# A change to a kernel

A Trainium2 kernel in raw Bass. Each change is traced through the code before it is run; then its result is given, and at the end why.

## The inputs

From the reference program:

~~~python
D_MODEL = 1024
BATCH = 1
SEQ = 1024
DEPTH = 1
DEC_BATCH = 8
DEC_SEQ = 1
PAST_LEN = 8192
PAGE_SIZE = 128
D_MIX = D_MODEL
D_A = D_MIX // 2
HEAD_A = 64
H_A = D_A // HEAD_A
LORA_W = 64
LORA_A = 64
LORA_G = 128
P_A = 3 * D_A + LORA_W + LORA_A + LORA_G
A_SPLITS = [D_A, 2 * D_A, 3 * D_A, 3 * D_A + LORA_W, 3 * D_A + LORA_W + LORA_A]
D_C = D_MIX - D_A
G_C = 8
HEAD_C = D_C // G_C
CHUNK = 128
P_C = 2 * D_C
P_TOTAL = P_A + P_C
N_KEYS = 128
N_EXPERTS = N_KEYS * N_KEYS
PEER_HEADS = 8
PEER_TOPK = 16
D_KEY = 256
D_HALF = D_KEY // 2
PEER_BLOCK = 128
D_PLE = 256
RMS_EPS = 1e-6
LN_EPS = 1e-5
GN_EPS = 64e-5
kernel_name = 'rwkv7_chunkgmlp_peer_hybrid_step'
~~~

The reference program's inputs, by name, type and shape:

~~~text
x_prompt: float32 [1, 1024, 1024]
x_sample: float32 [8, 1, 1024]
state_wkv: float32 [1, 8, 8, 64, 64]
state_shift: float32 [1, 8, 1792]
p_prompt: float32 [1, 1, 1024, 256]
p_sample: float32 [1, 8, 1, 256]
norm_mix_g: float32 [1, 1024]
w_in: float32 [1, 1024, 2816]
shift_mu: float32 [1, 1792]
rwkv_w0: float32 [1, 512]
rwkv_w2: float32 [1, 64, 512]
rwkv_a0: float32 [1, 512]
rwkv_a2: float32 [1, 64, 512]
rwkv_g2: float32 [1, 128, 512]
rwkv_k_k: float32 [1, 512]
rwkv_k_a: float32 [1, 512]
rwkv_r_k: float32 [1, 8, 64]
rwkv_ln_g: float32 [1, 512]
rwkv_ln_b: float32 [1, 512]
cmlp_ln_g: float32 [1, 512]
cmlp_ln_b: float32 [1, 512]
cmlp_ws: float32 [1, 8, 128, 128]
cmlp_bs: float32 [1, 8, 128]
w_out: float32 [1, 1024, 1024]
norm_ffn_g: float32 [1, 1024]
peer_wq: float32 [1, 1024, 2048]
peer_subkeys: float32 [1, 2, 128, 128]
peer_u: float32 [1, 16384, 1024]
peer_v: float32 [1, 16384, 1024]
norm_ple_g: float32 [1, 1024]
ple_w: float32 [1, 256, 1024]
ple_gate_w: float32 [1, 1024, 1024]
norm_final_g: float32 [1024]
~~~

## The kernel

This version passes the check below. Parts that the changes do not touch are left out, as marked.

~~~python
from contextlib import ExitStack
import math
import concourse.bass as bass
from concourse import mybir
F32 = mybir.dt.float32
U32 = mybir.dt.uint32
I32 = mybir.dt.int32
ALU = mybir.AluOpType
ACT = mybir.ActivationFunctionType
AX = mybir.AxisListType
P = 128
D = 1024
KT = D // P
T_PROMPT = 1024
NB = T_PROMPT // P
NS = 8
DA = 512
H = 8
HD = 64
PA = 1792
CH = 64
TOPK = 16
NK = 128
HK = H * TOPK
WC = 256
LEVELS = 6
NU, NV = 8, 8
# ... lines 28 to 44 left out
    return (i - 1) * PER_BLOCK[who] + sum(len(who(m)) for m in range(n)) + sum(e <= j for e in who(n))
TAIL_STAGES = ["t_sum", "t_norm", "t_turn", "t_xT"] + [f"gate{c}" for c in range(5)] + ["y_norm", "y"]
NORM = lambda name: [f"{name}_{part}" for part in ("mean", "var", "root", "scale")]
HALF_STAGES = lambda g: (
    [f"h{g}_{part}" for part in ("turn", "products", "TT", "TI")]
    + [f"h{g}_{part}{m}" for m in range(1, LEVELS) for part in ("merge", "update")]
# ... lines 51 to 57 stand in the diff
    + ["cand"] + [f"ctop{h}" for h in range(H)] + ["soft"]
    + [f"digit{half}{part}" for half in range(2) for part in "abc"] + ["expert"]
)
HALF = lambda g: {
    3 * g: [f"aT{g}", f"rT{g}", f"MakT{g}"] + [f"TXt{g}{m}" for m in range(1, LEVELS)] + [f"SR{g}0", f"dS{g}1"],
# ... lines 63 to 66 left out
TAIL_USES = {
    0: ["t_xT0", "gate0", "gate2"], 1: ["t_xT1", "gate1", "gate3"], 2: ["ple0"], 3: ["ple1"], 4: ["t_pT"], 5: [],
}
_IN = {b: [f"xT{b}"] + [f"win{c}" for c in range(11) if c % 2 == b] for b in (0, 1)}
_OUT = {b: [f"zT{b}"] + [f"wout{c}" for c in range(4) if c % 2 == b] + [f"x2T{b}"] for b in (0, 1)}
_Q = {2 + b: [f"q{h}" for h in range(H) if h % 2 == b] for b in (0, 1)}
_Q |= {4 + b: [f"sc{h}" for h in range(H) if h % 2 == b] for b in (0, 1)}
FRONT_USES = {
# ... lines 75 to 78 left out
    4: ["w_lora", "cum"] + HALF(1)[4] + _Q[4],
    5: ["a_lora", "pl"] + HALF(1)[5] + _Q[5],
}
SAMPLE_USES = {
    0: _IN[0] + _OUT[0], 1: _IN[1] + _OUT[1], 2: _Q[2], 3: ["loraT", "g_lora"] + _Q[3],
    4: ["w_lora"] + _Q[4], 5: ["a_lora"] + _Q[5] + ["eT"],
# ... lines 85 to 97 stand in the diff
    if name[0] == "h" and name[1].isdigit():
        name = "h" + name[2:]
    if name.startswith("digit"):
        name = "digit" + name[-1]
    return STAGE_WEIGHTS[name] if name in STAGE_WEIGHTS else STAGE_WEIGHTS[name.rstrip("0123456789")]
def uses_before(i, name, setup, tail, front, sample):
    if not isinstance(i, int):
        return (len(front) + len(tail)) * i + (len(setup) - 2 * len(tail) + (tail + front).index(name))
    here = (tail if i >= 2 else []) + (front if i < NB else sample if i == NB else [])
    before = len(setup) + len(front) * min(i, NB) + (len(sample) if i > NB else 0) + len(tail) * max(i - 2, 0)
    return before + here.index(name)
def build(nc, a, outs):
    y_prompt, y_sample, wkv_prompt, shift_prompt, wkv_sample, shift_sample, chunk_v = outs
    flat = lambda ap: ap.rearrange("a b d -> (a b) d")
    x_dram = {"p": flat(a["x_prompt"]), "s": flat(a["x_sample"])}
# ... lines 113 to 117 left out
    x1_s = scratch("x1_s", (T_PROMPT + NS, D))
    feat_s = scratch("feat_s", (6, NS, DA))
    ysamp_s = scratch("ysamp_s", (NS, DA))
    xn2_s = scratch("xn2_s", (NS, D))
    ctx = ExitStack()
    with ctx:
        sb = lambda name, shape, dt=F32: ctx.enter_context(nc.sbuf_tensor(name, shape, dt))
        sems = {}
        def sig(name):
            if name not in sems:
                sems[name] = ctx.enter_context(nc.semaphore(name))
            return sems[name]
        bank = [ctx.enter_context(nc.psum_tensor(f"bank{k}", [P, 512], F32)) for k in range(6)]
        acc = [ctx.enter_context(nc.psum_tensor(f"peer_acc{k}", [P, 512], F32)) for k in range(2)]
# ... lines 132 to 153 left out
        vring = sb("vring", [P, NV, D])
        idx_c = sb("idx_c", [P, NI, UNIT], U32)
        x = sb("x", [P, D])
        xT = sb("xT", [P, KT, P])
        z = sb("z", [P, D])
        uv = sb("uv", [P, D])
        xn2 = z
# ... lines 161 to 163 left out
        ft = sb("ft", [P, 4, 512])
# ... lines 165 to 167 left out
        ST = sb("ST", [64, H, HD])
        PL = sb("PL", [64, H, 2])
        st = sb("st", [P, 64])
        eps = sb("eps", [P, 3])
# ... lines 172 to 178 left out
        gate = sb("gate", [P, HK])
# ... lines 180 to 192 left out
        F_LW, F_A, F_G, F_KK, F_KH, F_PC, F_PI, F_PX = range(8)
# ... lines 194 to 198 left out
        col = lambda ap, k: ap[:, 512 * k:512 * k + 512]
# ... lines 200 to 210 left out
        def settle(eng):
            eng.sem_inc(sig("settled_" + eng_name[id(eng)]), 1)
# ... lines 213 to 224 left out
        def count(i, use):
            b = bank_of(i, use)
            return b, (0 if use.startswith("s_") else seq(i, b, use))
        def take(pe, i, use):
            b, n = count(i, use)
            wait_pos(pe, sig(f"bank{b}_read"), n)
            return bank[b]
        def filled(i, use, ins):
            ins.then_inc(sig(f"bank{count(i, use)[0]}_filled"), 1)
        def see(eng, i, use):
            b, n = count(i, use)
            eng.wait_ge(sig(f"bank{b}_filled"), n + 1)
            return bank[b]
        def has_read(i, use, ins):
            ins.then_inc(sig(f"bank{count(i, use)[0]}_read"), 1)
        def after_read(eng, i, use):
            b, n = count(i, use)
            eng.wait_ge(sig(f"bank{b}_read"), n + 1)
# ... lines 243 to 254 left out
        def load_w(sp, i, name):
            b, n = wseq(i, name)
            for half in range(2):
                wait_pos(sp, sig(f"w{b}{half}_used"), n)
                if not isinstance(n, int):
# ... lines 260 to 263 left out
                else:
                    c = int(name.lstrip("abcdefghijklmnopqrstuvwxyz"))
                    w = {"win": "w_in", "wout": "w_out", "wq": "peer_wq", "gate": "ple_gate_w"}[name.rstrip("0123456789")]
# ... lines 267 to 274 left out
        def rows(i):
            return "s" if isinstance(i, int) and i == NB else "p"
        def tok(i, ap):
            if rows(i) == "s":
                return ap[0:NS, :]
            return ap[i * P:(i + 1) * P, :] if isinstance(i, int) else ap[bass.ds(i * P, P), :]
        def bc(ap, shape, axis):
            return ap.unsqueeze(axis).to_broadcast(shape)
        def by_turns(first, second):
# ... lines 284 to 290 stand in the diff
            at = next(program, None)
            for name in stages:
                while at == name:
                    at = next(program, None)
                yield
            assert at is None, at
# ... lines 297 to 305 stand in the diff
                if has_peer:
# ... lines 307 to 315 stand in the diff
                    finish(i)
            iteration(0, False, False)
            iteration(1, False, True)
            with eng.Fori(2, NB) as i:
                iteration(i, True, True)
            iteration(NB, True, True)
            handoff(NB + 1)
            if eng is not nc.tensor:
                peer_sample()
            for _ in play(tail(NB + 1), TAIL_STAGES):
# ... lines 326 to 328 left out
            for _ in play(tail(NB + 2), TAIL_STAGES):
# ... lines 330 to 336 left out
        def _(sp):
            eng_name[id(sp)] = "sp"
            def hold(s, value):
                sp.wait_ge(s, value)
                if not isinstance(value, int):
                    settle(sp)
            s_par = sig("params_loaded")
            sp.dma_start(w2[:, :], a["rwkv_w2"][0]).then_inc(s_par, 16)
            sp.dma_start(a2[:, :], a["rwkv_a2"][0]).then_inc(s_par, 16)
            sp.dma_start(g2[:, :], a["rwkv_g2"][0]).then_inc(s_par, 16)
            sp.dma_start(ws00[:, :], a["cmlp_ws"][0, :, 0, 0:1].rearrange("g a -> a g").partition_broadcast(NS).rearrange("p a g -> p (a g)"),
                         allow_slow_non_contiguous=True).then_inc(s_par, 16)
            sp.dma_start(bs00[:, :], a["cmlp_bs"][0, :, 0:1].rearrange("g a -> a g").partition_broadcast(NS).rearrange("p a g -> p (a g)"),
                         allow_slow_non_contiguous=True).then_inc(s_par, 16)
            sp.dma_start(ft[:, 0:2, 0:P], a["peer_subkeys"][0].rearrange("c n d -> n c d")).then_inc(sig("raw_loaded"), 16)
            sp.dma_start(pa[:, 0:H * P].rearrange("p (g j) -> p g j", g=H), a["cmlp_ws"][0].rearrange("g i j -> i g j")).then_inc(sig("raw_loaded"), 16)
            sp.dma_start(vring[0:KT, 0, 0:P], a["norm_mix_g"][0].rearrange("(k p) -> k p", p=P)).then_inc(sig("raw_loaded"), 16)
            sp.dma_start(vring[0:KT, 0, P:2 * P], a["norm_ple_g"][0].rearrange("(k p) -> k p", p=P)).then_inc(sig("raw_loaded"), 16)
            sp.dma_start(vring[0:KT, 0, 2 * P:3 * P], a["cmlp_bs"][0]).then_inc(sig("raw_loaded"), 16)
            for nm in bcast_names:
                src = a[nm][0].rearrange("h d -> (h d)") if nm == "rwkv_r_k" else a[nm][0]
                sp.dma_start(par[nm][:, :], src.partition_broadcast(P)).then_inc(s_par, 16)
            hold(sig("zero_row"), 1)
# ... lines 360 to 371 stand in the diff
                if not isinstance(i, int) or i >= 2:
                    hold(sig("y_stored"), 16 * (i - 1))
                wait_pos(sp, sig("topk_done"), i)
                sp.dma_start(mu, a["shift_mu"][0].partition_broadcast(P)).then_inc(sig("mu_loaded"), 16)
                hold(sig("proj_ready"), i + 1)
                if rows(i) == "p":
                    sp.dma_start(proj_s[1 + i * P:1 + (i + 1) * P, :] if isinstance(i, int) else proj_s[bass.ds(i * P + 1, P), :], pa[:, :]).then_inc(sig("proj_stored"), 16)
                    load_w(sp, i, "win9")
                    hold(sig("proj_stored"), 16 * i + 16)
                    if isinstance(i, int) and i == 0:
                        hold(sig("zero_stored"), 16)
                    sp.dma_start(xm[:, :], tok(i, proj_s)).then_inc(sig("prev_loaded"), 16)
# ... lines 384 to 388 left out
                if rows(i) == "s":
                    hold(sig("vn_ready"), i + 1)
                    sp.dma_start(chunk_v[0].rearrange("b s d -> (b s) d"), uv[0:NS, DA:D]).then_inc(sig("out_stored"), 16)
                if rows(i) == "s":
                    hold(sig("sfeat_ready"), 1)
                    for k, src in enumerate((xm[0:NS, 0:DA], feat[0:NS, F_KH, :], xm[0:NS, 2 * DA:3 * DA], feat[0:NS, F_PC, :], feat[0:NS, F_KK, :], feat[0:NS, F_A, :])):
                        sp.dma_start(feat_s[k], src).then_inc(sig("sfeat_stored"), 16)
                    hold(sig("sfeat_stored"), 96)
                    sp.dma_start(ms[0:64, 0, 0:384].rearrange("p (k d) -> p k d", k=6), feat_s.rearrange("k b (h d) -> (b h) k d", h=H)).then_inc(sig("sfeat_loaded"), 16)
                    for v4 in range(4):
                        if v4:
                            hold(sig("swkv_used"), v4)
                        sp.dma_start(ft[0:64, 0:2, :].rearrange("p a n -> p (a n)"), a["state_wkv"][0, :, :, 16 * v4:16 * v4 + 16, :].rearrange("b h v k -> (b h) (v k)")).then_inc(sig("swkv_loaded"), 16)
                        hold(sig("swkv_new"), v4 + 1)
                        sp.dma_start(wkv_sample[0, :, :, 16 * v4:16 * v4 + 16, :].rearrange("b h v k -> (b h) (v k)"), ft[0:64, 0:2, :].rearrange("p a n -> p (a n)")).then_inc(sig("swkv_stored"), 16)
                        hold(sig("swkv_stored"), 16 * v4 + 16)
                        sp.sem_inc(sig("swkv_used"), 1)
                    sp.dma_start(ysamp_s.rearrange("b (h d) -> (b h) d", h=H), ms[0:64, 1, 0:64]).then_inc(sig("sy_stored"), 16)
                    hold(sig("sy_stored"), 16)
                    sp.dma_start(yv[0:NS, :], ysamp_s).then_inc(sig("sy_loaded"), 16)
                hold(sig("wkv_done"), i + 1)
                load_w(sp, i, "wout0")
                load_w(sp, i, "wout1")
                sp.dma_start(x[0:n, :], tok(i, x_dram[rows(i)])).then_inc(sig("xres_loaded"), 16)
# ... lines 413 to 416 left out
                hold(sig("gain_free"), i + 1)
                sp.dma_start(gain, a["norm_ffn_g"][0].partition_broadcast(P)).then_inc(sig("gain_loaded"), 16)
                hold(sig("x1_ready"), i + 1)
                sp.dma_start(x1_s[T_PROMPT:T_PROMPT + NS, :] if rows(i) == "s" else tok(i, x1_s), x[0:n, :]).then_inc(sig("x1_stored"), 16)
                for h in range(2, H):
                    load_w(sp, i, f"wq{h}")
                if rows(i) == "s":
                    hold(sig("xn2_ready"), i + 1)
                    sp.dma_start(xn2_s, xn2[0:NS, :]).then_inc(sig("sxn2_stored"), 16)
                hold(sig("x1_stored"), 16 * i + 16)
                hold(sig("x_norm_done"), i + 1)
                yield
            def tail(i):
                j = i - 2
                sample = isinstance(i, int) and j == NB
                n = NS if sample else P
                load_w(sp, i, "ple")
                load_w(sp, i, "gate0")
                src = x1_s[T_PROMPT:T_PROMPT + NS, :] if sample else tok(j, x1_s)
                sp.dma_start(x[0:n, :], src).then_inc(sig("x1_loaded"), 16)
                sp.dma_start(gain, a["norm_final_g"].partition_broadcast(P)).then_inc(sig("fgain_loaded"), 16)
# ... lines 438 to 450 stand in the diff
                    hold(sig("y_stored"), 16 * j + 16)
                yield
            def peer_sample():
                hold(sig("sxn2_stored"), 16)
                hold(sig("vpe_used"), NB * PER_BLOCK[pe_experts])
                hold(sig("vve_used"), NB * PER_BLOCK[ve_experts])
                for t in range(NS):
                    sp.dma_start(vring[:, t, :], xn2_s[t].partition_broadcast(P)).then_inc(sig(f"sxt{t}_loaded"), 16)
            drive(front, tail, lambda i, n, j: None, lambda i: None, lambda i: None, peer_sample, sp)
            sp.dma_start(shift_prompt[0], proj_s[T_PROMPT:T_PROMPT + 1, :]).then_inc(sig("out_stored"), 16)
            hold(sig("wkv_rows"), 1)
            sp.dma_start(wkv_prompt[0, 0].rearrange("h v k -> v h k"), ms[0:64, 0, :].rearrange("v (h k) -> v h k", h=H)).then_inc(sig("out_stored"), 16)
            hold(sig("out_stored"), 16 * 4)
        @block.gpsimd
        def _(gp):
            eng_name[id(gp)] = "gp"
            steps = [0]
            def link(ins):
                steps[0] += 1
                ins.then_inc(sig("gp_step"), 1)
                gp.wait_ge(sig("gp_step"), steps[0])
# ... lines 472 to 474 left out
            gp.sem_inc(sig("zero_row"), 1)
# ... lines 476 to 501 left out
            gp.sem_inc(sig("consts_ready"), 1)
# ... lines 503 to 520 left out
            def gather_v(i, n, j):
# ... lines 522 to 528 left out
                gp.indirect_dma_start(vring[:, s, :], None, peer_v, bass.IndirectOffsetOnAxis(ap=idx_c[:, n % NI, j:j + 1], axis=0)).then_inc(sig(f"v{s}_full"), 16)
# ... lines 530 to 541 left out
            def peer_sample():
                gp.wait_ge(sig("handed"), NB + 1)
                for t in range(NS):
                    gp.indirect_dma_start(uring[:, t, :], None, peer_u, bass.IndirectOffsetOnAxis(ap=sidx[:, t:t + 1], axis=0)).then_inc(sig(f"u{t}_full"), 16)
                for t in range(NS):
                    gp.wait_ge(sig("sxt_used"), t + 1)
                    gp.indirect_dma_start(vring[:, t, :], None, peer_v, bass.IndirectOffsetOnAxis(ap=sidx[:, t:t + 1], axis=0)).then_inc(sig(f"v{t}_full"), 16)
# ... lines 549 to 553 left out
        def _(pe):
            eng_name[id(pe)] = "pe"
            mm = nc.tensor.matmul
            def turn(out, in_):
                n = in_.shape[0]
                return nc.tensor.transpose(out, in_, ident[0:n, 0:n])
            pe.wait_ge(sig("consts_ready"), 1)
            pe.wait_ge(sig("raw_loaded"), 16 * 5)
            for c in range(2):
                last = turn(bank[0][:, c * P:(c + 1) * P], ft[:, c, 0:P])
            filled(0, "s_sk", last)
            for g in range(H):
                last = turn(bank[1 + g // 4][:, (g % 4) * P:(g % 4 + 1) * P], pa[:, g * P:(g + 1) * P])
                if g % 4 == 3:
                    filled(0, f"s_ws{g // 4}", last)
            for k in range(3):
                last = turn(bank[3][:, k * KT:(k + 1) * KT], vring[0:KT, 0, k * P:(k + 1) * P])
            filled(0, "s_vec", last)
            pe.wait_ge(sig("params_loaded"), 16 * (5 + len(bcast_names)))
            def turn_rows(i, use, src, n):
                for half in range(2):
                    b = take(pe, i, f"{use}{half}")
                    settle(pe)
                    for k in range(4):
                        last = turn(b[:, k * n:(k + 1) * n], src[0:n, (4 * half + k) * P:(4 * half + k + 1) * P])
                    filled(i, f"{use}{half}", last)
            def stream(i, name, n):
                b = take(pe, i, name)
                settle(pe)
                for half in range(2):
                    w, used = wchunk(pe, i, name, half)
                    w = w.rearrange("p (k n) -> p k n", k=KT)
                    for k in range(half * KT // 2, (half + 1) * KT // 2):
                        last = mm(b[0:n, 0:WC], xT[:, k, 0:n], w[:, k, :], start=(k == 0), stop=(k == KT - 1))
                    if half == 0:
                        last.then_inc(used, 1)
                filled(i, name, last)
                pe.wait_ge(sig(f"bank{bank_of(i, name)}_filled"), count(i, name)[1] + 1)
                pe.sem_inc(used, 1)
            def heads4(i, use, fn, g):
                b = take(pe, i, use)
                settle(pe)
                for h in range(4):
                    last = fn(b, h, 4 * g + h)
                filled(i, use, last)
            def front(i):
# ... lines 600 to 602 left out
                pe.wait_ge(sig("xn_ready"), i + 1)
# ... lines 604 to 616 left out
                last = turn(b[:, 2 * P:2 * P + n], xm[0:n, 3 * DA + 128:PA])
# ... lines 618 to 623 left out
                if prompt:
                    yield "kk"
                    pe.wait_ge(sig("vn_ready"), i + 1)
                    b = take(pe, i, "spatial")
                    settle(pe)
                    for g in range(H):
                        last = mm(b[:, g * HD:(g + 1) * HD], wsT[:, g, :], uv[:, DA + g * HD:DA + (g + 1) * HD], start=True, stop=True)
# ... lines 631 to 638 left out
                    for h in range(H):
                        last = mm(b[0:64, 2 * h:2 * h + 2], feat[:, F_LW, h * HD:(h + 1) * HD], chunk_of[:, :], start=True, stop=True)
# ... lines 641 to 654 left out
                for h in range(H + 1):
# ... lines 656 to 659 left out
                    if h < H:
                        b = take(pe, i, f"q{h}")
                        settle(pe)
                        for c in range(2):
                            w, used = wchunk(pe, i, f"wq{h}", c)
                            w = w.rearrange("p (c k n) -> p c k n", c=2, k=KT)
                            for k in range(KT):
                                last = mm(b[:, c * P:c * P + n], w[:, c, k, :], xT[:, k, 0:n], start=(k == 0), stop=(k == KT - 1))
                            if c == 0:
                                last.then_inc(used, 1)
                        filled(i, f"q{h}", last)
                        pe.wait_ge(sig(f"bank{bank_of(i, f'q{h}')}_filled"), count(i, f"q{h}")[1] + 1)
                        pe.sem_inc(used, 1)
# ... lines 673 to 680 left out
            def keys(i, h, n):
# ... lines 682 to 684 left out
                for c in range(2):
                    last = mm(b[0:n, c * NK:(c + 1) * NK], query(h)[:, c, 0:n], skT[:, c, :], start=True, stop=True)
                filled(i, f"sc{h}", last)
            def half(i, g):
# ... lines 689 to 694 left out
                A, B, K, R = hatsT[g]
# ... lines 696 to 726 left out
                for q in range(2):
# ... lines 728 to 735 left out
                    for h in range(4):
                        last = mm(hv(b, 4 + h), hd(R, h), ST[:, 4 * g + h, :], start=True, stop=True)
# ... lines 738 to 743 left out
                    for h in range(4):
                        hh = 4 * g + h
                        mm(hv(b, h)[0:64, :], hv(feat[:, F_A, :], hh), hv(SMg[:, 2 + q, :], h), start=True, stop=False)
                        last = mm(hv(b, h)[0:64, :], hv(feat[:, F_PI, :], hh), hv(feat[:, V0 if q == 0 else V1, :], hh), start=False, stop=True)
# ... lines 748 to 751 left out
                for h in range(4):
# ... lines 753 to 755 left out
                    last = mm(hv(b, h), hd(MrkT[g], h), hv(v, hh), start=False, stop=True)
                filled(i, f"Y{g}", last)
            def tail(i):
                j = i - 2
                n = NS if isinstance(i, int) and j == NB else P
                yield "t_norm"
                pe.wait_ge(sig("p_loaded"), 16 * j + 16)
                b = take(pe, i, "t_pT")
                settle(pe)
                turn(b[:, 0:n], ptile[0:n, 0:P])
                filled(i, "t_pT", turn(b[:, P:P + n], ptile[0:n, P:2 * P]))
                after_read(pe, i, "t_pT")
                w, used0 = wchunk(pe, i, "ple", 0)
                w, used1 = wchunk(pe, i, "ple", 1)
                w = w.rearrange("p (k n) -> p k n", k=2)
                for c in range(2):
                    b = take(pe, i, f"ple{c}")
                    settle(pe)
                    for k in range(2):
                        last = mm(b[0:n, :], loraT[:, k, 0:n], w[:, k, c * 512:(c + 1) * 512], start=(k == 0), stop=(k == 1))
                    filled(i, f"ple{c}", last)
                pe.wait_ge(sig("bank3_filled"), count(i, "ple1")[1] + 1)
                pe.sem_inc(used0, 1)
                pe.sem_inc(used1, 1)
                yield "t_turn"
                pe.wait_ge(sig("t_xn_ready"), j + 1)
                turn_rows(i, "t_xT", z, n)
                for c in range(4):
                    yield f"gate{c}"
                    if c == 0:
                        after_read(pe, i, "t_xT0")
                        after_read(pe, i, "t_xT1")
                    stream(i, f"gate{c}", n)
            def sum_v(i, n, j):
# ... lines 790 to 793 left out
                for c in range(2):
                    last = mm(acc[c][:, :], dg[:, n % 2, at, :], vring[:, s, c * 512:(c + 1) * 512],
                              start=(n + at == 0), stop=(n == UNITS - 1 and j == pe_experts(n)[-1]))
                last.then_inc(sig("vpe_used"), 1)
# ... lines 798 to 808 left out
            def peer_sample():
                pe.wait_ge(sig("acc_read"), NB)
                pe.wait_ge(sig("diag_ready"), NB * UNITS + 1)
                for t in range(NS):
                    pe.wait_ge(sig(f"v{t}_full"), 16 * (NB * (UNITS // 2) + 1))
                    for c in range(2):
                        last = mm(acc[c][0:NS, :], sdg[:, t, :], vring[:, t, c * 512:(c + 1) * 512], start=(t == 0), stop=(t == NS - 1))
                last.then_inc(sig("sample_summed"), 1)
            drive(front, tail, expert, finish, lambda i: None, peer_sample, pe)
            pe.wait_ge(sig("ST0_ready"), NB * 2 + 1)
            pe.wait_ge(sig("ST1_ready"), NB * 2 + 1)
            pe.wait_ge(sig("bank1_read"), count(NB + 2, "gate3")[1] + 1)
            for h in range(H):
                last = turn(bank[1][0:64, h * HD:(h + 1) * HD], ST[:, h, :])
            last.then_inc(sig("wkv_turned"), 1)
        @block.scalar
        def _(act):
            eng_name[id(act)] = "act"
            steps = [0]
            def fn(out, in_, f, **kw):
                return nc.scalar.activation(out, in_, f, **kw)
            def link(ins):
                steps[0] += 1
                ins.then_inc(sig("act_step"), 1)
                act.wait_ge(sig("act_step"), steps[0])
# ... lines 834 to 837 left out
                    act.sem_clear(sig("act_step"))
                steps[0] = 0
            def evac(i, use, dst, cols, parts=P, f=ACT.Copy, **kw):
                b = see(act, i, use)
                has_read(i, use, fn(dst, b[0:parts, 0:cols], f, **kw))
            act.wait_ge(sig("consts_ready"), 1)
            def sqrt_of(i, name, src, dst, **kw):
# ... lines 845 to 851 stand in the diff
                prompt = rows(i) == "p"
# ... lines 853 to 862 stand in the diff
                        wait_pos(act, sig("gain_used"), i)
                        if not isinstance(i, int) or i >= 2:
                            act.wait_ge(sig("y_ready"), i - 1)
                    if c < 7:
                        evac(i, f"win{c}", pa[0:n, c * WC:(c + 1) * WC], WC, n)
                    else:
                        evac(i, f"win{c}", uv[0:n, (c - 7) * WC:(c - 6) * WC], WC, n, ACT.Gelu)
                    if c == 6:
                        act.wait_ge(sig("bank0_read"), count(i, "win6")[1] + 1)
                        act.wait_ge(sig("bank1_read"), count(i, "win5")[1] + 1)
                        act.sem_inc(sig("proj_ready"), 1)
# ... lines 874 to 881 stand in the diff
                fn(xm[0:n, 3 * DA + 128:PA], xm[0:n, 3 * DA + 128:PA], ACT.Sigmoid).then_inc(sig("lora_in"), 1)
# ... lines 883 to 888 stand in the diff
                act.wait_ge(sig("az_ready"), i + 1)
                fn(feat[0:n, F_A, :], feat[0:n, F_A, :], ACT.Sigmoid).then_inc(sig("a_sig"), 1)
                evac(i, "g_lora", feat[0:n, F_G, :], DA, n)
                yield "kk"
                sqrt_of(i + 1, "kk", st[0:n, 32:40], st[0:n, 40:48])
                yield "cum"
                if prompt:
                    act.wait_ge(sig("cex_ready"), i + 1)
                    b = see(act, i, "cum")
                    link(fn(feat[:, F_PC, :], b[:, :], ACT.Exp))
                    has_read(i, "cum", fn(feat[:, F_PI, :], b[:, :], ACT.Exp, scale=-1.0))
                    link(fn(feat[:, F_PX, :], feat[:, F_PX, :], ACT.Exp))
                    b = see(act, i, "pl")
                    has_read(i, "pl", fn(PL[:, :, :].rearrange("p h q -> p (h q)"), b[0:64, 0:2 * H], ACT.Exp))
                    act.wait_ge(sig("bank4_read"), count(i, "cum")[1] + 1)
                    act.sem_inc(sig("exps_ready"), 1)
                    yield "masked_v"
                    act.wait_ge(sig("hats_ready"), i + 1)
                    fn(feat[0:64, V0, :], xm[0:64, 2 * DA:3 * DA], ACT.Copy)
                    fn(feat[64:128, V1, :], xm[64:128, 2 * DA:3 * DA], ACT.Copy).then_inc(sig("v01_ready"), 1)
                    yield from by_turns(half(i, 0), half(i, 1))
                else:
                    act.wait_ge(sig("lw_ready"), i + 1)
                    fn(feat[0:n, F_PC, :], feat[0:n, F_LW, :], ACT.Exp).then_inc(sig("exps_ready"), 1)
                yield "gn_root"
                sqrt_of(i + 1, "gn", st[0:n, 16:24], st[0:n, 24:32], scale=1.0 / HD, bias=eps[0:n, 2:3])
                yield "gn_gate"
                for k in range(2):
                    b = see(act, i, f"zT{k}")
                    has_read(i, f"zT{k}", fn(xT[:, 4 * k:4 * k + 4, 0:n], b[:, 0:4 * n].rearrange("p (k t) -> p k t", k=4), ACT.Copy))
                yield "norm2"
# ... lines 920 to 934 left out
                fn(gate[0:n, :], cv[0:n, :], ACT.Exp).then_inc(sig("cv_exp"), 1)
# ... lines 936 to 948 left out
            def tail(i):
                j = i - 2
                n = NS if isinstance(i, int) and j == NB else P
                yield "t_norm"
                act.wait_ge(sig("x2_ready"), j + 1)
                rms_root("n3", n, 6)
                b = see(act, i, "t_pT")
                has_read(i, "t_pT", fn(loraT[:, 0:2, 0:n], b[:, 0:2 * P].rearrange("p (k t) -> p k t", k=2)[:, :, 0:n], ACT.Copy))
                evac(i, "ple0", uv[0:n, 0:512], 512, n)
                evac(i, "ple1", uv[0:n, 512:1024], 512, n)
                yield "t_turn"
                act.wait_ge(sig("n3_rs"), j + 1)
                fn(z[0:n, :], x[0:n, :], ACT.Copy, scale=st[0:n, 8:9]).then_inc(sig("t_xn_ready"), 1)
                for c in range(4):
                    yield f"gate{c}"
                    evac(i, f"gate{c}", xn_gate(c)[0:n, :], WC, n, ACT.Sigmoid)
                yield "y_norm"
                act.wait_ge(sig("x3_ready"), j + 1)
                rms_root("n4", n, 9)
                restart()
            def expert(i, n, j):
                if j == 0 and n:
                    diagonals(i, n - 1)
                if j == UNIT - 1:
                    act.wait_ge(sig("u_used"), (i - 1) * HK + (n + 1) * UNIT)
                    fn(pg[:, n % 2, :], ph[:, n % 2, :], ACT.Gelu).then_inc(sig("gelu_ready"), 1)
            def diagonals(i, n):
# ... lines 976 to 978 left out
                for at, j in enumerate(pe_experts(n)):
                    last = fn(dg[:, n % 2, at, :], ident[:, :], ACT.Copy, scale=pact[:, n % 2, j:j + 1])
                last.then_inc(sig("diag_ready"), 1)
            def peer_sample():
                act.wait_ge(sig("sxt_used"), NS)
                fn(pg[:, :, :].rearrange("p a b -> p (a b)"), ph[:, :, :].rearrange("p a b -> p (a b)"), ACT.Gelu).then_inc(sig("gelu_ready"), 1)
            drive(front, tail, expert, lambda i: diagonals(i, UNITS - 1), lambda i: None, peer_sample, act)
            act.wait_ge(sig("wkv_turned"), 1)
            fn(ms[0:64, 0, :], bank[1][0:64, :], ACT.Copy).then_inc(sig("wkv_rows"), 1)
        @block.vector
        def _(ve):
# ... lines 990 to 992 left out
            def link(ins):
                steps[0] += 1
                ins.then_inc(sig("ve_step"), 1)
                ve.wait_ge(sig("ve_step"), steps[0])
# ... lines 997 to 1016 left out
            ve.sem_inc(sig("ST0_ready"), 1)
            ve.sem_inc(sig("ST1_ready"), 1)
            link(v.memset(sm[:, 2:4, :], 0.0))
            restart()
            def root_to_scale(name, i, n, col):
                ve.wait_ge(sig(name + "_root"), i)
                return v.reciprocal(st[0:n, col + 2:col + 3], st[0:n, col + 1:col + 2])
            def group_norm(name, i, n, src, dst, g, b):
                s3 = lambda ap: ap.rearrange("p (h d) -> p h d", h=H)
                yield f"{name}_mean"
                if name == "ln":
                    ve.wait_ge(sig("uv_ready"), i)
                elif isinstance(i, int) and i == NB + 1:
                    ve.wait_ge(sig("sy_loaded"), 16)
                link(v.tensor_reduce(st[0:n, 48:56], s3(src), AX.X, ALU.add))
                link(v.tensor_scalar(st[0:n, 48:56], st[0:n, 48:56], 1.0 / HD, None, ALU.mult))
                link(tt(s3(dst), s3(src), bc(st[0:n, 48:56], [n, H, HD], 2), ALU.subtract))
                yield f"{name}_var"
                link(tt(scr(0)[0:n, :], dst, dst, ALU.mult))
                v.tensor_reduce(st[0:n, 16:24], s3(scr(0)[0:n, :]), AX.X, ALU.add).then_inc(sig(name + "_var"), 1)
                yield f"{name}_scale"
                ve.wait_ge(sig(name + "_root"), i)
                link(v.reciprocal(st[0:n, 24:32], st[0:n, 24:32]))
                link(tt(s3(dst), s3(dst), bc(st[0:n, 24:32], [n, H, HD], 2), ALU.mult))
                link(tt(dst, dst, par[g][0:n, :], ALU.mult))
                link(tt(dst, dst, par[b][0:n, :], ALU.add))
            def front(i):
                n = NS if rows(i) == "s" else P
                prompt = rows(i) == "p"
                f = lambda k: feat[0:n, k, :]
                r, k_, v_ = (xm[0:n, c * DA:(c + 1) * DA] for c in range(3))
                s3 = lambda ap: ap.rearrange("p (h d) -> p h d", h=H)
                yield "turn"
                root_to_scale("n1", i + 1, n, 0).then_inc(sig("n1_rs"), 1)
                yield "xT"
                for k in range(2):
# ... lines 1053 to 1060 stand in the diff
                link(tt(xm[0:n, :], xm[0:n, :], pa[0:n, :], ALU.subtract))
                yield "shift1"
                ve.wait_ge(sig("mu_loaded"), 16 * i + 16)
# ... lines 1064 to 1069 stand in the diff
                has_read(i, "w_lora", tt(f(F_LW), b[0:n, :], par["rwkv_w0"][0:n, :], ALU.add))
                after_read(ve, i, "w_lora")
                ve.sem_inc(sig("wz_ready"), 1)
                b = see(ve, i, "a_lora")
                has_read(i, "a_lora", tt(f(F_A), b[0:n, :], par["rwkv_a0"][0:n, :], ALU.add))
                after_read(ve, i, "a_lora")
                ve.sem_inc(sig("az_ready"), 1)
                yield "kk"
                link(tt(f(F_KK), k_, par["rwkv_k_k"][0:n, :], ALU.mult))
                link(tt(scr(0)[0:n, :], f(F_KK), f(F_KK), ALU.mult))
                v.tensor_reduce(st[0:n, 32:40], s3(scr(0)[0:n, :]), AX.X, ALU.add).then_inc(sig("kk_var"), 1)
                yield "gmlp"
                ve.wait_ge(sig("w_sig"), i + 1)
                v.tensor_scalar(f(F_LW), f(F_LW), -math.exp(-0.5), None, ALU.mult).then_inc(sig("lw_ready"), 1)
                if prompt:
                    b = see(ve, i, "spatial")
                    has_read(i, "spatial", tt(s3(scr(1)), s3(b[:, :]), bc(vecs[:, KO, :], [P, H, HD], 2), ALU.add))
                    after_read(ve, i, "spatial")
                else:
                    link(tt(s3(scr(1)[0:n, :]), s3(uv[0:n, DA:D]), bc(ws00[:, :], [n, H, HD], 2), ALU.mult))
                    link(tt(s3(scr(1)[0:n, :]), s3(scr(1)[0:n, :]), bc(bs00[:, :], [n, H, HD], 2), ALU.add))
                link(tt(z[0:n, DA:D], uv[0:n, 0:DA], scr(1)[0:n, :], ALU.mult))
                yield "key"
# ... lines 1093 to 1096 left out
                yield "bonus"
                link(tt(scr(0)[0:n, :], r, f(F_KH), ALU.mult))
                link(tt(scr(0)[0:n, :], scr(0)[0:n, :], par["rwkv_r_k"][0:n, :], ALU.mult))
                link(v.tensor_reduce(st[0:n, 56:64], s3(scr(0)[0:n, :]), AX.X, ALU.add))
                yield "kk_norm"
# ... lines 1102 to 1124 left out
                else:
                    ve.wait_ge(sig("exps_ready"), i + 1)
                    ve.sem_inc(sig("sfeat_ready"), 1)
                    yield from sample_step()
                ve.sem_inc(sig("wkv_done"), 1)
# ... lines 1130 to 1135 left out
                tt(z[0:n, 0:DA], yv[0:n, :], f(F_G), ALU.mult).then_inc(sig("z_ready"), 1)
                ve.sem_inc(sig("gain_free"), 1)
# ... lines 1138 to 1145 left out
                ve.sem_inc(sig("x1_ready"), 1)
# ... lines 1147 to 1149 left out
                stt(xn2[0:n, :], x[0:n, :], st[0:n, 5:6], gain[0:n, :], ALU.mult, ALU.mult).then_inc(sig("xn2_ready"), 1)
                ve.wait_ge(sig("xn2_ready"), i + 1)
                ve.sem_inc(sig("gain_used"), 1)
                ve.sem_inc(sig("x_norm_done"), 1)
# ... lines 1154 to 1162 left out
                cand = sc_all[0:n, :].rearrange("p (h a b) -> p h a b", h=H, a=TOPK)
# ... lines 1164 to 1172 left out
                tt(c3(cv[0:n, :]), c3(cv[0:n, :]), bc(st[0:n, 48:56], [n, H, TOPK], 2), ALU.subtract).then_inc(sig("cv_ready"), 1)
# ... lines 1174 to 1196 left out
                ve.sem_inc(sig("topk_done"), 1)
# ... lines 1198 to 1226 left out
            def half(i, g):
# ... lines 1228 to 1264 left out
                for q in range(2):
# ... lines 1266 to 1276 left out
                    tt(STg, STg, bc(PL[:, 4 * g:4 * g + 4, q], [64, 4, HD], 2), ALU.mult).then_inc(sig(f"ST{g}_ready"), 1)
# ... lines 1278 to 1281 left out
            def handoff(i):
                if not isinstance(i, int) or 0 < i <= NB:
                    v.tensor_copy(pgate[:, :], gate[:, :])
                    v.tensor_copy(px[:, :], xn2[:, :]).then_inc(sig("handed"), 1)
                    ve.wait_ge(sig("handed"), i)
                elif i == NB + 1:
# ... lines 1288 to 1291 left out
                    ve.sem_inc(sig("handed"), 1)
            def take_sums(i):
# ... lines 1294 to 1306 left out
                ve.sem_inc(sig("x2_ready"), 1)
                ve.sem_inc(sig("acc_read"), 1)
            def tail(i):
                j = i - 2
                n = NS if isinstance(i, int) and j == NB else P
                yield "t_sum"
                take_sums(i)
                yield "t_turn"
                root_to_scale("n3", j + 1, n, 6).then_inc(sig("n3_rs"), 1)
                yield "t_xT"
                for k in range(2):
                    b = see(ve, i, f"t_xT{k}")
                    has_read(i, f"t_xT{k}", tt(xT[:, 4 * k:4 * k + 4, 0:n], b[:, 0:4 * n].rearrange("p (k t) -> p k t", k=4),
                                               bc(vecs[:, KN, 4 * k:4 * k + 4], [P, 4, n], 2), ALU.mult))
                for c in range(4):
                    yield f"gate{c + 1}"
                    if c == 0:
                        after_read(ve, i, "ple1")
                    after_read(ve, i, f"gate{c}")
                    link(tt(xn_gate(c)[0:n, :], xn_gate(c)[0:n, :], uv[0:n, c * WC:(c + 1) * WC], ALU.mult))
                    link(tt(x[0:n, c * WC:(c + 1) * WC], xn_gate(c)[0:n, :], x[0:n, c * WC:(c + 1) * WC], ALU.add))
                ve.sem_inc(sig("x3_ready"), 1)
                yield "y"
                link(root_to_scale("n4", j + 1, n, 9))
                ve.wait_ge(sig("fgain_loaded"), 16 * j + 16)
                stt(x[0:n, :], x[0:n, :], st[0:n, 11:12], gain[0:n, :], ALU.mult, ALU.mult).then_inc(sig("y_ready"), 1)
                restart()
# ... lines 1334 to 1347 left out
            def expert(i, n, j):
                s = n % 2 * UNIT + j
                ve.wait_ge(sig(f"u{s}_full"), 16 * ((i - 1) * (UNITS // 2) + n // 2 + 1))
                v.tensor_tensor_reduce(out=uring[:, s, :], in0=uring[:, s, :], in1=px[:, :], scale=1.0, scalar=0.0,
                                       op0=ALU.mult, op1=ALU.add, accum_out=ph[:, n % 2, j:j + 1]).then_inc(sig("u_used"), 1)
# ... lines 1353 to 1362 left out
            def peer_sample():
                for t in range(NS):
                    ve.wait_ge(sig(f"u{t}_full"), 16 * (NB * (UNITS // 2) + 1))
                    ve.wait_ge(sig(f"sxt{t}_loaded"), 16)
                    v.tensor_tensor_reduce(out=uring[:, t, :], in0=uring[:, t, :], in1=vring[:, t, :], scale=1.0, scalar=0.0,
                                           op0=ALU.mult, op1=ALU.add, accum_out=ph[:, t // UNIT, t % UNIT:t % UNIT + 1]).then_inc(sig("sxt_used"), 1)
# ... lines 1369 to 1396 left out
~~~

## The check

Each version is built for the chip and then run in the instruction-level simulator with its race detector on. The run must end, and the outputs must be finite and agree with the reference within bounds. A version can fail by a data race, a semaphore race, a deadlock, NaN or inf, wrong values, a read of memory that it has not written, or a refusal by the build. The simulator fills memory that was never written with NaN and refuses most reads of bytes that still belong to an earlier tile.

## Change 1, to the kernel above

~~~diff
--- before.py
+++ after.py
@@ -51,7 +51,7 @@
     + [f"h{g}_{part}" for part in ("solve", "SR0", "dS0", "SR1", "dS1", "Y")]
 )
 FRONT_STAGES = (
-    ["norm", "turn", "xT"] + [f"win{c}" for c in range(11)] + NORM("ln") + ["shift0", "shift1", "shift2", "lora"] + ["lora_add", "kk", "gmlp", "key", "bonus", "kk_norm", "cum", "hats0", "hats1", "masked_v"]
+    ["norm", "turn", "xT"] + [f"win{c}" for c in range(11)] + ["shift0", "shift1", "shift2", "lora"] + NORM("ln") + ["lora_add", "kk", "gmlp", "key", "bonus", "kk_norm", "cum", "hats0", "hats1", "masked_v"]
     + [stage for both in zip(HALF_STAGES(0), HALF_STAGES(1)) for stage in both]
     + NORM("gn") + ["gn_bonus", "gn_gate"] + [f"wout{c}" for c in range(5)] + ["norm2", "xn2", "x2T"]
     + [f"{part}{h}" for h in range(H + 2) for part in ("q", "top")]
@@ -85,13 +85,15 @@
 }
 W_TAIL = ["ple"] + [f"gate{c}" for c in range(4)]
 W_FRONT = [f"win{c}" for c in range(11)] + [f"wout{c}" for c in range(4)] + [f"wq{h}" for h in range(H)]
+BOTH_STAGES = (TAIL_STAGES[:TAIL_STAGES.index("gate2")] + ["norm"] + ["gate2", "gate3", "turn", "gate4", "xT", "y_norm", "y"]
+               + FRONT_STAGES[FRONT_STAGES.index("win0"):])
 STAGE_WEIGHTS = {
-    "t_sum": 33, "t_norm": 25, "t_turn": 15, "t_xT": 13, "gate4": 10, "gate": 45, "y_norm": 10, "y": 14, "norm": 12, "norm2": 12,
-    "turn": 15, "xT": 14, "win": 45, "ln_mean": 26, "ln_var": 20, "ln_root": 5, "ln_scale": 30, "shift": 32, "lora": 55,
+    "t_sum": 33, "t_norm": 25, "t_turn": 15, "t_xT": 13, "gate4": 10, "gate": 48, "y_norm": 10, "y": 14, "norm": 12, "norm2": 12,
+    "turn": 15, "xT": 14, "win": 55, "ln_mean": 26, "ln_var": 20, "ln_root": 5, "ln_scale": 30, "shift": 32, "lora": 55,
     "lora_add": 20, "kk": 30, "gmlp": 30, "key": 20, "bonus": 30, "kk_norm": 24, "cum": 14, "hats": 20, "masked_v": 20,
     "h_turn": 36, "h_products": 26, "h_TT": 32, "h_TI": 36, "h_merge": 48, "h_update": 18, "h_update5": 8, "h_solve": 28,
     "h_SR": 14, "h_dS": 14, "h_Y": 14, "gn_mean": 20, "gn_var": 16, "gn_root": 5, "gn_scale": 24, "gn_bonus": 18, "gn_gate": 20,
-    "wout4": 8, "wout": 45, "xn2": 16, "x2T": 18, "q": 42, "top": 20, "q8": 22, "q9": 20, "cand": 36, "ctop": 30, "soft": 14,
+    "wout4": 8, "wout": 45, "xn2": 16, "x2T": 18, "q": 40, "top": 20, "q8": 22, "q9": 20, "cand": 36, "ctop": 30, "soft": 14,
     "digita": 40, "digitb": 38, "digitc": 32, "expert": 20,
 }
 def stage_weight(name):
@@ -284,7 +286,7 @@
             programs = [first, second]
             names = [next(program, None) for program in programs]
             while any(names):
-                k = min((FRONT_STAGES.index(name), k) for k, name in enumerate(names) if name)[1]
+                k = min((BOTH_STAGES.index(name), k) for k, name in enumerate(names) if name)[1]
                 yield names[k]
                 names[k] = next(programs[k], None)
         def play(program, stages):
@@ -297,9 +299,12 @@
         def drive(front, tail, expert, finish, handoff, peer_sample, eng):
             def iteration(i, has_tail, has_peer):
                 handoff(i)
-                stages = play(tail(i), TAIL_STAGES) if has_tail else iter(())
-                both = (s for part in (stages, play(front(i), FRONT_STAGES)) for s in part)
-                names = (TAIL_STAGES if has_tail else []) + FRONT_STAGES
+                if has_tail:
+                    names = BOTH_STAGES
+                    run = play(by_turns(tail(i), front(i)), names)
+                else:
+                    names = FRONT_STAGES
+                    run = play(front(i), names)
                 before = [sum(stage_weight(name) for name in names[:k]) for k in range(len(names))]
                 span = before[-1] + stage_weight(names[-1])
                 total, done = len(names), 0
@@ -307,9 +312,9 @@
                     for k in range(HK):
                         expert(i, k // UNIT, k % UNIT)
                         while done < total and before[done] * SPREAD < (k + 1) * span:
-                            next(both)
+                            next(run)
                             done += 1
-                for _ in both:
+                for _ in run:
                     done += 1
                 assert done == total
                 if has_peer:
@@ -360,12 +365,14 @@
             sp.dma_start(proj_s[0:1, :], xm[0:1, :]).then_inc(sig("zero_stored"), 16)
             def load_x(i):
                 n = NS if rows(i) == "s" else P
-                sp.dma_start(uv[0:n, :], tok(i, x_dram[rows(i)])).then_inc(sig("x_loaded"), 16)
+                sp.dma_start(z[0:n, :], tok(i, x_dram[rows(i)])).then_inc(sig("x_loaded"), 16)
             def front(i):
                 n = NS if rows(i) == "s" else P
                 if isinstance(i, int) and i < 2:
                     load_w(sp, i, "win0")
                     load_w(sp, i, "win1")
+                    if i:
+                        hold(sig("handed"), i)
                     load_x(i)
                 for c in range(2, 9):
                     load_w(sp, i, f"win{c}")
@@ -438,13 +445,14 @@
                 hold(sig("topk_done"), i if not isinstance(i, int) else min(i, NB + 1))
                 sp.dma_start(ptile[0:n, :], tok(NB if sample else j, ple_dram["s" if sample else "p"])).then_inc(sig("p_loaded"), 16)
                 load_w(sp, i, "gate1")
+                if not isinstance(i, int) or i <= NB:
+                    hold(sig("bank1_filled"), count(i, "t_xT1")[1] + 1)
+                    load_x(i)
                 load_w(sp, i, "gate2")
                 load_w(sp, i, "gate3")
                 if not isinstance(i, int) or i <= NB:
                     load_w(sp, i, "win0")
                     load_w(sp, i, "win1")
-                    hold(sig("x3_ready"), j + 1)
-                    load_x(i)
                 hold(sig("y_ready"), j + 1)
                 sp.dma_start(tok(NB if sample else j, y_dram["s" if sample else "p"]), x[0:n, :]).then_inc(sig("y_stored"), 16)
                 if isinstance(i, int) and i > NB:
@@ -845,7 +853,7 @@
                 act.wait_ge(sig(name + "_var"), i)
                 fn(dst, src, ACT.Sqrt, **kw).then_inc(sig(name + "_root"), 1)
             def rms_root(name, n, col, x=x):
-                link(fn(z[0:n, :], x[0:n, :], ACT.Square, accum_out=st[0:n, col:col + 1]))
+                link(fn(ft[0:n, 0:2, :].rearrange("p a n -> p (a n)"), x[0:n, :], ACT.Square, accum_out=st[0:n, col:col + 1]))
                 fn(st[0:n, col + 1:col + 2], st[0:n, col:col + 1], ACT.Sqrt, scale=1.0 / D, bias=eps[0:n, 0:1]).then_inc(sig(name + "_root"), 1)
             def front(i):
                 n = NS if rows(i) == "s" else P
@@ -853,10 +861,10 @@
                 yield "norm"
                 wait_pos(act, sig("handed"), i)
                 act.wait_ge(sig("x_loaded"), 16 * i + 16)
-                rms_root("n1", n, 0, uv)
+                rms_root("n1", n, 0, z)
                 yield "turn"
                 act.wait_ge(sig("n1_rs"), i + 1)
-                fn(z[0:n, :], uv[0:n, :], ACT.Copy, scale=st[0:n, 2:3]).then_inc(sig("xn_ready"), 1)
+                fn(z[0:n, :], z[0:n, :], ACT.Copy, scale=st[0:n, 2:3]).then_inc(sig("xn_ready"), 1)
                 for c in range(11):
                     yield f"win{c}"
                     if c == 0:
@@ -874,8 +882,6 @@
                 act.wait_ge(sig("bank0_read"), count(i, "win10")[1] + 1)
                 act.wait_ge(sig("bank1_read"), count(i, "win9")[1] + 1)
                 act.sem_inc(sig("uv_ready"), 1)
-                yield "ln_root"
-                sqrt_of(i + 1, "ln", st[0:n, 16:24], st[0:n, 24:32], scale=1.0 / HD, bias=eps[0:n, 1:2])
                 yield "lora"
                 act.wait_ge(sig("xm_ready"), i + 1)
                 link(fn(xm[0:n, 3 * DA:3 * DA + 64], xm[0:n, 3 * DA:3 * DA + 64], ACT.Tanh))
@@ -883,6 +889,8 @@
                 b = see(act, i, "loraT")
                 link(fn(loraT[0:64, 0:2, 0:n], b[0:64, 0:2 * P].rearrange("p (k t) -> p k t", k=2)[:, :, 0:n], ACT.Copy))
                 has_read(i, "loraT", fn(loraT[:, 2, 0:n], b[:, 2 * P:2 * P + n], ACT.Copy))
+                yield "ln_root"
+                sqrt_of(i + 1, "ln", st[0:n, 16:24], st[0:n, 24:32], scale=1.0 / HD, bias=eps[0:n, 1:2])
                 yield "lora_add"
                 act.wait_ge(sig("wz_ready"), i + 1)
                 fn(feat[0:n, F_LW, :], feat[0:n, F_LW, :], ACT.Sigmoid).then_inc(sig("w_sig"), 1)
@@ -1053,8 +1061,6 @@
                     b = see(ve, i, f"xT{k}")
                     has_read(i, f"xT{k}", tt(xT[:, 4 * k:4 * k + 4, 0:n], b[:, 0:4 * n].rearrange("p (k t) -> p k t", k=4),
                                              bc(vecs[:, KM, 4 * k:4 * k + 4], [P, 4, n], 2), ALU.mult))
-                yield from group_norm("ln", i + 1, n, uv[0:n, DA:D], uv[0:n, DA:D], "cmlp_ln_g", "cmlp_ln_b")
-                ve.sem_inc(sig("vn_ready"), 1)
                 yield "shift0"
                 ve.wait_ge(sig("prev_loaded"), 16 * i + 16)
                 ve.wait_ge(sig("proj_ready"), i + 1)
@@ -1064,6 +1070,8 @@
                 link(tt(xm[0:n, :], xm[0:n, :], mu[0:n, :], ALU.mult))
                 yield "shift2"
                 tt(xm[0:n, :], xm[0:n, :], pa[0:n, :], ALU.add).then_inc(sig("xm_ready"), 1)
+                yield from group_norm("ln", i + 1, n, uv[0:n, DA:D], uv[0:n, DA:D], "cmlp_ln_g", "cmlp_ln_b")
+                ve.sem_inc(sig("vn_ready"), 1)
                 yield "lora_add"
                 ve.wait_ge(sig("xm_ready"), i + 1)
                 b = see(ve, i, "w_lora")
~~~

### Trace

1. The hunks, in order.
- FRONT_STAGES: the four ln stages move behind shift and lora.
- BOTH_STAGES is new and merges tail and front stages. Three weights change (gate, win, q).
- by_turns ranks by BOTH_STAGES.
- drive: tail and front run interleaved for i >= 2.
- load_x targets `z`, not `uv`. For i = 1 it first holds `handed`.
- sp tail: load_x moves behind `bank1_filled` of t_xT1. The `x3_ready` hold goes.
- rms_root: the junk output of Square moves from `z` to `ft[0:n, 0:2, :]`, for n1, n3, n4 and presumably n2.
- act norm and turn: source `z`, scaled in place.
- act: ln_root moves behind lora.
- ve: group_norm "ln" moves behind shift2.

2. Stage lists. BOTH_STAGES is t_sum, t_norm, t_turn, t_xT, gate0, gate1, norm, gate2, gate3, turn, gate4, xT, y_norm, y, then FRONT from win0. That holds all 11 tail stages and every front stage once. Weights resolve: "gate2" strips to "gate", "win10" to "win". `assert done == total` is satisfied, because play yields once per name.

3. Does sp survive by_turns, with its bare `yield`? Priming runs the whole tail, then the whole front up to the bare yield, and both names are None. `while any(names)` ends at once, play sees None, and the names still count out. The order is tail then front, as sp needs.

4. Does the middle trip deadlock, say i = 3?
- sp: ple, gate0, x1, p, gate1, then the hold on t_xT1, load_x, gate2, gate3, win0, win1, then `y_ready`.
- PE: t_xT, gate0, gate1, gate2, gate3, then the front turns.
- act: gate0, gate1, norm (x_loaded 64), gate2, gate3, turn, y_norm.
- ve: gate1 to gate3, turn (n1_root), gate4, xT, y.

t_xT1 needs only t_xn_ready, before any gate. n1_root comes before act's gate2, n1_rs after ve's gate3 stage, and act's turn waits for it before y_norm. No cycle shows.

5. `z` in iterations i >= 2. act writes `z` at t_turn and PE transposes it into t_xT0 and t_xT1. The Trainium skill's PSUM page says matmuls start and complete in program order, so the increment on the last t_xT1 transpose covers the t_xT0 reads too. sp then loads x. The px copy from xn2 (= `z`) came earlier on ve, before n3_rs. Whether `xn_gate` lies in `z` or `ft` is in omitted lines, and no verdict is built on it.

6. `xT`: ve's "xT" stage overwrites what the gate matmuls read. It comes after ve's gate4 stage, whose `after_read(ve, i, f"gate{c}")` with c = 3 waits until act has read the last gate bank. The gate matmuls are finished by then, so this closes.

7. `z` at i = 1: `hold(sig("handed"), i)` waits for 1, and that increment sits on `v.tensor_copy(px[:, :], xn2[:, :])`, the last reader of `z` in iteration 0. At i = 0 no printed line touches `z` earlier.

8. The moved ln. ve needs `uv_ready`, which act posts after win10 and before lora. act's lora needs `xm_ready` from shift2, now before ln on ve. act's ln_root follows its loraT evacuation, which needs only PE. PE first asks `vn_ready` at "kk". The order holds and nothing waits backwards.

9. The new destination `ft` for Square. In iterations i >= 2, n3 follows `x2_ready` and n4 follows `x3_ready`. At i = 1, n1 follows `handed` 1. The first trip is different, since `ft` has a role in the setup:
`sp.dma_start(ft[:, 0:2, 0:P], a["peer_subkeys"][0]...).then_inc(sig("raw_loaded"), 16)`
and on PE, after `consts_ready` and `raw_loaded` 80:
`last = turn(bank[0][:, c * P:(c + 1) * P], ft[:, c, 0:P])`.
So a DMA writes columns 0..127 of rows 0 and 1 of `ft`, and PE reads them. What holds act's n1 at i = 0 behind these?

10. act's waits before that Square:
- `act.wait_ge(sig("consts_ready"), 1)`, posted by gp. PE waits on the same increment before its transposes, so this cannot place act after them.
- `wait_pos(act, sig("handed"), i)` with i = 0. `handoff(0)` on ve falls in neither branch, so no increment is available and the position asked for is 0.
- `act.wait_ge(sig("x_loaded"), 16)`.

11. Does x_loaded carry the order? sp issues the raw loads, the parameter loads, `hold(sig("zero_row"), 1)` (gp), the zero row store, win0 and win1 (first use of their slots, position 0), and load_x, which has no hold at i = 0 because of `if i:`. No printed sp line on that path waits on raw_loaded, a PE bank or a setup evacuation. The Trainium skill's DMA page says that DMAs, even through one engine, are not ordered, and only the completion semaphore orders them. So x_loaded = 16 does not prove that PE read the subkeys from `ft`.

12. Could act have met PE in its own setup? The lines between `act.wait_ge(sig("consts_ready"), 1)` and front(0) are only function definitions (sqrt_of, rms_root, front), and the gap before them is inside the restart helper. ve's setup evacuations come in omitted lines, but act's first dependence on ve is `n1_rs`, after the Square.

13. The bytes overlap. Square at i = 0 writes `ft[0:128, 0:2, 0:512]`, all 1024 columns. PE reads `ft[:, 0, 0:128]` and `ft[:, 1, 0:128]`, and the DMA writes the same. Before the change the junk went to `z`, which the setup never names, so no order was needed. Now act's write races PE's read. If Square came first against PE, skT would hold squares, but the missing order is there on every schedule.

14. Remaining places. The in-place `fn(z, z, ACT.Copy, scale=...)` follows the Square on the same engine and n1_rs. The sample's `ft` loads and stores by sp in front(NB) precede `sy_loaded`, which ve's gn awaits before x1_ready, so n2 and later are ordered behind them. The operands are SBUF fp32 on ScalarE, which is legal.

15. Weighing. The stage interleave, the `z` reload and the ln move close on printed lines. The Square into `ft` at i = 0 is unordered with the setup transposes that share its bytes, and this comes right at the start. The race detector should report it before any wrong number is compared. The remaining doubt is an unseen wait inside load_w or wait_pos. The forecast is a data race.

Verdict before the run: it fails with a data race (chance of passing: 7 in 100).

### Result

The version failed with a data race.

~~~text
RaceCondition: Single-core race (core 0)
WRITE(ft) without proper synchronization with prior op READ(ft) which is PE instruction #1, but this WRITE is only synchronized with PE instructions through #0.
Prior Instruction I-6395 :  PE Matmult wait:S[raw_loaded]>=80 out=[dt.float32@bank0_set:[[512, 128], [1, 128]]] in=[dt.float32@ident_set:[[128, 128], [1, 128]], dt.float32@ft_set:[[2048, 128], [1, 128]]] start_tensor_calc=True stop_tensor_calc=True is_transpose=True tile_size=(128, 128) tile_position=(0, 0) 
Current Instruction I-11531 : ACT Activation wait:S[x_loaded]>=16 out=[dt.float32@ft_set:[[2048, 128], [1, 1024]], dt.float32@st_set:[[64, 128], [1, 1]]] in=[dt.float32@z_set:[[1024, 128], [1, 1024]], 0, 1, 0] func=ActivationFunctionType.Square  update:S[act_step]++1
~~~

## Trying a fix

Steps 9 to 13 found this fault. I-11531 is the Square of n1, now writing 1024 columns of `ft` behind `x_loaded` 16 alone; I-6395 is PE's first subkey transpose, behind `raw_loaded` 80. The scalar engine must wait for `s_sk`, whose increment follows both transposes.

~~~diff
--- before.py
+++ after.py
@@ -850,4 +850,5 @@
                 has_read(i, use, fn(dst, b[0:parts, 0:cols], f, **kw))
             act.wait_ge(sig("consts_ready"), 1)
+            see(act, 0, "s_sk")
             def sqrt_of(i, name, src, dst, **kw):
                 act.wait_ge(sig(name + "_var"), i)
~~~

`see(act, 0, "s_sk")` waits for the first fill of bank 0, posted by PE's second subkey transpose. PE itself waited for `raw_loaded` 80, so the subkey DMA is ordered too. PE needs nothing from the scalar engine there, and later fills follow the counted one in PE's order, so neither a deadlock nor a semaphore race is expected. The remaining risk is a second conflict in left-out lines, likely an alias of `ft` or the place of `xn_gate`. Chance of passing: 77 in 100.

The patched version passed the check.

The run confirms that waiting for `s_sk` orders the pair and that no second conflict fails the check; the patched version was not run on a chip. It cures the fault and gives up the freedom of the first Square to overlap the subkey transposes. "`x_loaded` 16 alone" is false: `consts_ready` also precedes the Square, without ordering it after PE.

## Why change 1 failed

The rule comes from the Trainium skill's overview: engines run in parallel, and unsynchronized access to the same memory is a real hazard. The passing kernel had the same `ft` lines; Square writing `z` protected them. On a chip the numbers could thus come out wrong, if ACT overtook PE and PE transposed squares in place of subkeys (not run).

The trace in hindsight. The forecast was right. Steps 9 to 11 decided it, asking what holds the first Square behind the setup transposes and finding that `x_loaded` does not. The result settles step 15's doubt about "an unseen wait inside load_w or wait_pos": none orders the pair. Step 4 is false in "t_xT1 needs only t_xn_ready": `turn_rows` also calls `take`, which waits on `bank1_read`. Step 7's `px` copy runs in `handoff(1)`, at the start of iteration 1 and not in iteration 0. Step 15's "close on printed lines" says too much: step 5 had left the place of `xn_gate`, which the gate stages write, to omitted lines. Step 13's "which the setup never names" and step 12's "only function definitions" rest partly on left-out lines. Square against the subkey DMA is not in the message; the patched version's wait covers it too, since PE waits on `raw_loaded` before the transposes that fill `s_sk`.

To carry over. When a change moves a scratch output into another buffer, look up every other use of that buffer, the setup's and the writing engine's own included, and check that the new write is ordered against each read or write of the same bytes. Check the first trip separately, as position 0 of a loop semaphore may wait for nothing.
